# A change to a kernel

A Trainium2 kernel in Tile. Each change is traced through the code before it is run; then its result is given, and at the end why.

## The inputs

From the reference program:

~~~python
D_MODEL = 1024
BATCH = 1
SEQ = 256
DEPTH = 2
GRID_W = 64
CTX_LEN = 256
A_HEADS = 8
A_KV_HEADS = 2
A_HEAD_DIM = 64
A_WINDOW = 128
A_BLOCK = 128
ROPE_BASE = 10000.0
B_HEADS = 4
B_DK = 128
B_DV = 128
C_HEADS = 4
C_DK = 96
C_DV = 192
C_GATE_RANK = 16
C_GATE_TAU = 16.0
D_GROUPS = 4
D_GROUP_DIM = 64
CHUNK = 64
N_EXPERTS = 16
N_GROUPS = 4
E_PER_GROUP = N_EXPERTS // N_GROUPS
TOP_K = 2
D_FF = 512
N_EVEN = (DEPTH + 1) // 2
N_ODD = DEPTH // 2
A_Q = A_HEADS * A_HEAD_DIM
A_KV = A_KV_HEADS * A_HEAD_DIM
B_KW = B_HEADS * B_DK
B_VW = B_HEADS * B_DV
C_KW = C_HEADS * C_DK
C_VW = C_HEADS * C_DV
D_W = D_GROUPS * D_GROUP_DIM
IN_EVEN = A_Q + 2 * A_KV + 3 * B_KW + 2 * B_VW
MIX_EVEN = A_Q + B_VW
IN_ODD = 2 * C_KW + 2 * C_VW + 2 * C_GATE_RANK + D_W
MIX_ODD = C_VW + D_W
DEEPNORM_ALPHA = (2 * DEPTH) ** 0.25
DEEPNORM_BETA = (8 * DEPTH) ** -0.25
LN_EPS = 1e-5
NEG = -1e30
kernel_name = "hybrid_dit_swa_hgrn2_gla_fnet_moe"
_drawn_inputs = setup_inputs
def setup_inputs(seed: int = 0) -> dict:
    key = jax.random.key(seed)
    ks = jax.random.split(key, 24)
    f32 = jnp.float32
    D = D_MODEL
    def nrm(k, shape, scale):
        return jax.random.normal(k, shape, f32) * scale
    return {
        'x': nrm(ks[0], (BATCH, SEQ, D), 1.0),
        'c': nrm(ks[1], (BATCH, D), 1.0),
        'ctx': nrm(ks[2], (BATCH, CTX_LEN, D), 1.0),
        'c_ctx': nrm(ks[3], (D,), 1.0),
        'w_ada': nrm(ks[4], (DEPTH, D, 6 * D), 0.5 * D ** -0.5),
        'b_ada': nrm(ks[5], (DEPTH, 6 * D), 0.02),
        'ln_g': 1.0 + nrm(ks[6], (DEPTH, 2, D), 0.02),
        'ln_b': nrm(ks[7], (DEPTH, 2, D), 0.02),
        'w_in_even': nrm(ks[8], (N_EVEN, D, IN_EVEN), D ** -0.5),
        'attn_sink': nrm(ks[9], (N_EVEN, A_HEADS), 0.5),
        'hgrn_lb_logits': nrm(ks[10], (2, N_EVEN + 1, B_KW), 0.5),
        'hgrn_norm': 1.0 + nrm(ks[11], (N_EVEN, B_VW), 0.02),
        'w_out_even': nrm(ks[12], (N_EVEN, MIX_EVEN, D), DEEPNORM_BETA * MIX_EVEN ** -0.5),
        'w_in_odd': nrm(ks[13], (N_ODD, D, IN_ODD), D ** -0.5),
        'gla_gate_w': nrm(ks[14], (N_ODD, 2, C_GATE_RANK, C_KW), C_GATE_RANK ** -0.5),
        'gla_gate_b': nrm(ks[15], (N_ODD, 2, C_KW), 0.5),
        'gla_norm': 1.0 + nrm(ks[16], (N_ODD, C_VW), 0.02),
        'w_out_odd': nrm(ks[17], (N_ODD, MIX_ODD, D), DEEPNORM_BETA * MIX_ODD ** -0.5),
        'w_router': nrm(ks[18], (D, N_EXPERTS), D ** -0.5),
        'b_router': nrm(ks[19], (N_EXPERTS,), 0.01),
        'w_expert_gate': nrm(ks[20], (DEPTH, N_EXPERTS, D, D_FF), D ** -0.5),
        'w_expert_up': nrm(ks[21], (DEPTH, N_EXPERTS, D, D_FF), D ** -0.5),
        'w_expert_down': nrm(ks[22], (DEPTH, N_EXPERTS, D_FF, D), DEEPNORM_BETA * D_FF ** -0.5),
    }
def setup_inputs(seed=0):
    import zlib
    import numpy as np
    out = dict(_drawn_inputs(seed))
    spreads = {}
    factors = {'ctx': 3.476,
     'c_ctx': 2.684,
     'b_ada': 2.959,
     'attn_sink': 8.0,
     'hgrn_lb_logits': 3.048,
     'hgrn_norm': 33.391,
     'gla_gate_w': 5.016,
     'gla_gate_b': 3.971,
     'gla_norm': 45.571}
    for name, (base, spread) in spreads.items():
        noise = np.random.default_rng([zlib.crc32(name.encode()), seed]).standard_normal(out[name].shape)
        drawn = base * np.exp(spread * noise) if base else spread * noise
        out[name] = __import__('jax').numpy.asarray(drawn.astype(out[name].dtype))
    for name, factor in factors.items():
        out[name] = (out[name] * factor).astype(out[name].dtype)
    return out
~~~

## The kernel

This version passes the check below. Parts that the changes do not touch are left out, as marked.

~~~python
from contextlib import ExitStack, contextmanager
import numpy as np
import concourse.bass as bass
import concourse.tile as tile
from concourse import mybir
from concourse._compat import with_exitstack
FP = mybir.dt.float32
FR = mybir.dt.float32r
BF = mybir.dt.bfloat16
I32 = mybir.dt.int32
AF = mybir.ActivationFunctionType
OP = mybir.AluOpType
# ... lines 13 to 15 left out
D = 1024
# ... lines 17 to 20 left out
NW = 3
NX = 9
NR = 2 + NX + NW
NE_ = 4
DEPTH = 3
SEQ = [4 * (i % 4) + i // 4 for i in range(NE)]
def _consts():
# ... lines 28 to 30 left out
    def add(name, a):
# ... lines 32 to 37 left out
        parts.append(b)
# ... lines 39 to 66 left out
    same = (a // 64) == (b // 64)
# ... lines 68 to 105 left out
def hybrid_dit_kernel(ctx: ExitStack, tc: tile.TileContext, *aps, dbg=None, stop=99):
# ... lines 107 to 115 left out
    def pool(stack, name, bufs=1, side="left"):
        return stack.enter_context(tc.tile_pool(name=name, bufs=bufs, side=side, reuse_waits="tile"))
    cp = ctx.enter_context(tc.tile_pool(name="cp", bufs=1))
    wp = ctx.enter_context(tc.tile_pool(name="wp", bufs=NW))
    small = ctx.enter_context(tc.tile_pool(name="small", bufs=2))
    adap = ctx.enter_context(tc.tile_pool(name="adap", bufs=2))
    rp = ctx.enter_context(tc.tile_pool(name="rp", bufs=1, side="right", reuse_waits="tile"))
# ... lines 123 to 169 left out
    def load_w(src, k, n, pool=wp):
# ... lines 171 to 193 left out
    def norm_cols(lr):
# ... lines 195 to 198 left out
        yield
# ... lines 200 to 202 left out
        yield
    bz = cp.tile([128, 512], FP, name="bz")
    nc.gpsimd.memset(bz, 0.0)
    def ada_load(l, j, ring=None):
        src = w_ada[l][:, j * 512:(j + 1) * 512]
        ws = []
        for q in range(2):
            w = ring.tile([128, 4, 512]) if ring else wp.tile([128, 4, 512], FP, name="w", tag="w")
            nc.sync.dma_start(w, src[q * 512:(q + 1) * 512, :].rearrange("(k p) n -> p k n", p=128))
            ws.append(w)
        return ws, (l, j)
    def ada_part(ld):
        ws = ld[0]
# ... lines 216 to 222 left out
    def ada_col(l, j, ld=None):
        sb = adap.tile([128, 512], FP, name="adas", tag="adas")
        nc.scalar.copy(sb, ada_part(ld or ada_load(l, j)))
        ps = trt()
        for f in range(4):
            nc.tensor.matmul(ps[:, 2 * f:2 * f + 2], sb[:, f * 128:(f + 1) * 128], C("sel2"), start=True, stop=True,
                             skip_group_check=True)
        o = cols[:, l, SLOT[j // 2], (j % 2) * 4:(j % 2) * 4 + 4, :]
        nc.vector.tensor_tensor(o, ps[:, 0:8].rearrange("p (f r) -> p f r", r=2),
                                bcol[:, l, j, :, None].to_broadcast([128, 4, 2]), op=OP.add)
    def ada_row(l, j, dsts, add1=0.0, col=False, ld=None, bz_=None):
        ld = ld or ada_load(l, j)
# ... lines 235 to 239 left out
        yield
# ... lines 241 to 288 left out
    def ln_stats_act(a, junk):
# ... lines 290 to 293 left out
        nc.vector.tensor_scalar(mv[:, 1:2], sm[:, 0:1], -1.0 / D, None, op0=OP.mult)
        nc.vector.tensor_scalar(mv[:, 0:1], sm[:, 0:1], 1.0 / D, None, op0=OP.mult)
        nc.scalar.activation(junk, a, AF.Square, bias=mv[:, 1:2], accum_out=sm[:, 1:2])
        rstd_act(rs, sm[:, 1:2], 1.0 / D)
# ... lines 298 to 349 left out
    def affine_rows(p, l, i):
        g = p.tile([128, D], FP, name=f"lng{l}{i}")
        b = p.tile([128, D], FP, name=f"lnb{l}{i}")
# ... lines 353 to 370 left out
        ws = p.tile(shp, FP, name="rw0", bufs=1)
# ... lines 372 to 476 left out
            V.tensor_tensor(jt, ge[:, :, 0:NU], ge[:, :, 1:NU + 1], op=OP.subtract)
            V.scalar_tensor_tensor(rk, rj, -64.0, rk, op0=OP.mult, op1=OP.add)
            V.tensor_tensor(R, C("iota")[:, None, :].to_broadcast([128, 2, 64]),
                            rk[:, :, None].to_broadcast([128, 2, 64]), op=OP.is_equal)
            last = n == NB - 1
            if last:
                ci = self.p.tile([1, 2, 16], I32, name="rci")
                for q, w_ in enumerate((32, 64)):
                    V.tensor_scalar(ci[:, q], ps[0:1, 16:32], float(w_ - 1), None, op0=OP.add)
                    V.tensor_scalar(self.cni[:, q], ci[:, q], 5 + q, None, op0=OP.logical_shift_right)
                V.tensor_reduce(self.cni[:, 2, 0:1], self.cni[:, 1], axis=AX.X, op=OP.max)
            if self.l:
                gates(g)
                f = g[:, :, None]
            else:
                f = C(f"tok{NB}").rearrange("p (i b) -> p i b", i=2)[:, :, b:b + 1]
            V.tensor_tensor(jt, jt, f.to_broadcast([128, 2, NU]), op=OP.mult)
            V.tensor_tensor(Cm, OH[:, :, :, None].to_broadcast([128, 2, 16, NU]),
                            jt[:, :, None, :].to_broadcast([128, 2, 16, NU]), op=OP.mult)
            if self.l:
                for j in range(NU):
                    for o in (0, 64):
                        for i in range(2):
                            nc.tensor.matmul(self.tps[o:o + 64, j * 16:j * 16 + 16], R[:, i], Cm[:, i, :, j],
                                             start=n == 0 and i == 0 and j == 0, stop=last and i == 1,
                                             skip_group_check=True, tile_position=(0, o))
                if last:
                    V.tensor_copy(self.gt, self.tps[:, 0:16 * NU].rearrange("p (u e) -> p u e", u=NU))
                return
            for o in range(2):
                for i in range(2):
                    nc.tensor.matmul(self.tps[o * 64:o * 64 + 64, 0:8 * NU], R[:, i],
                                     Cm[:, i].rearrange("p e j -> p (e j)")[:, o::2], start=n == 0 and i == 0,
                                     stop=last and i == 1, skip_group_check=True, tile_position=(0, o * 64))
            if last:
                V.tensor_scalar(self.io[:, 1], self.tps[:, 0:8 * NU], float(NONE), None, op0=OP.add)
                V.tensor_scalar(self.io[:, 0], self.io[:, 1], NONE | (self.NT - 1), None, op0=OP.bitwise_and)
            gates(self.pw[:, :, b])
    def chunk_att(at, kt, qq, nb, d):
        ap = mmt()
        av = ap.rearrange("p (b t) -> p b t", b=4)
        msk = C("ub" if d else "uf").bitcast(u32)
        rng = []
        for i in range(4):
            ps, c0 = i * 32, (i // 2) * 64
            if (i % 2 == 0) != (d == 1):
                rng.append((ps, c0, c0 + 64))
            else:
                rng.append((ps, ps, ps + 32))
        for b in range(nb):
            for ps, lo, hi in rng:
                nc.tensor.matmul(av[ps:ps + 32, b, lo:hi], kt[:, b, ps:ps + 32], qq[:, b, 1, lo:hi], start=True,
                                 stop=True, skip_group_check=True, tile_position=(0, ps))
        for ps, lo, hi in rng:
            nc.vector.copy_predicated(at[ps:ps + 32, :, lo:hi],
                                      msk[ps:ps + 32, None, lo:hi].to_broadcast([32, nb, hi - lo]),
                                      av[ps:ps + 32, 0:nb, lo:hi])
    ORDER = ([0, 1, 2, 3, 4, 5, 6, 7], [3, 2, 1, 0, 7, 6, 5, 4])
    def mixer0(s0, sr):
        win = w_in_even[0]
        sc2 = rp.tile([128, 2, D], FP, name="sc2", tag="m", bufs=2)
        sh2 = rp.tile([128, 2, D], FP, name="sh2", tag="m", bufs=2)
        mA = pool(s0, "mA")
        g1 = mA.tile([128, 2, D], FP, name="g1")
        sx = ExitStack()
        mC = pool(sx, "mC", side="right")
        hx = mC.tile([128, 8, 512], FP, name="hx")
        qT = mC.tile([128, 4, 512], FP, name="qT")
        sm = s0.enter_context(ExitStack())
        m0 = pool(sm, "m0")
        zx = m0.tile([128, 4, D], FP, name="zx")
        z = zx.rearrange("p (d c) (e n) -> p d (c e) n", d=2, e=2)
        hqT, hi = hx[:, 0:4], hx[:, 4:8]
        gate = m0.tile([128, 4, 512], FP, name="gate")
        kT2 = [m0.tile([128, 2, 512], FR, name=f"kT{i}") for i in range(2)]
        v = m0.tile([128, 4, 128], FP, name="v")
        mk = m0.tile([128, 2, 128], BF, name="mk")
        idb = m0.tile([128, 128], BF, name="idb")
        snk = m0.tile([128, 8], FP, name="snk")
        def fill0():
# ... lines 557 to 562 stand in the diff
            xn, xT = zx, hx
            m2 = pool(sa, "m2", 2)
            sq_ = sa.enter_context(ExitStack())
            mq = pool(sq_, "mq0")
            att_c[0] = mq.tile([128, n1 - n0], FP, name="att_c")
            nc.scalar.dma_start(xn[:, 2:4, :], x[0].rearrange("(b p) n -> p b n", p=128))
            lds = [ada_load(0, j) for j in (2, 0)]
            nc.scalar.dma_start(xn[:, 0:2, :], ctxin[0].rearrange("(b p) n -> p b n", p=128))
            lds += [ada_load(0, j) for j in (3, 1)]
            for n, b in enumerate((2, 3, 0, 1)):
                normalize(xn[:, b, :], xn[:, b, :])
                xn_transpose(xT, xn[:, b, :], b)
                if n < 2:
                    ada_col(*lds[n][1], lds[n])
            modulate_split(0, xT, up, range(4))
            for ld in lds[2:]:
                ada_col(*ld[1], ld)
            wt = split_w(m2, win[:, 512:768], 8, 256)
            nc.sync.dma_start(att_c[0], cst_d[:, n0:n1])
            modulate_split(0, xT, up, range(4, 8))
            if "uT0" in dbg:
                ud = m1.tile([128, 8, 512], FP, name="ud")
                nc.vector.tensor_tensor(ud, up[0].bitcast(FP), up[1].bitcast(FP), op=OP.add)
                dump("uT0", ud)
            if stop < 1:
                return None
            row_bcast(snk, attn_sink[0:1, :])
            def feat(wt, o, dst_fn):
                ps = mmt()
                mm3(ps, lambda i, k: wt[i][:, k, o:o + 128], lambda i, k: up[i][:, k, :], 8)
                dst_fn(ps)
            def toks(wt, n, o, dst_fn, bp):
                ps = mmt()
                for i2 in range(2):
                    b = bp * 2 + i2
                    mm3(ps[:, i2 * n:(i2 + 1) * n], lambda i, k: up[i][:, k, b * 128:(b + 1) * 128],
                        lambda i, k: wt[i][:, k, o:o + n], 8)
                dst_fn(ps[:, 0:2 * n].rearrange("p (b n) -> p b n", b=2), bp)
            def rope(t):
                ps = trt()
                nc.tensor.matmul(ps[:, 0:256], C("perm"), t, start=True, stop=True)
                r = mq.tile([128, 256], FP, name="rot", tag="rot")
                nc.vector.tensor_tensor(r, ps[:, 0:256], C("sin"), op=OP.mult)
                nc.vector.tensor_tensor(t, t, C("cos"), op=OP.mult)
                nc.vector.tensor_tensor(t, t, r, op=OP.add)
            def low_bound():
                lr = mz.tile([4, 512], FP, name="lr")
                nc.scalar.dma_start(lr, lbl.rearrange("d i n -> (d i) n"))
                yield
                lt = trt()
                for q in range(4):
                    nc.tensor.transpose(lt[:, q * 4:q * 4 + 4], lr[:, q * 128:(q + 1) * 128], ident[0:4, 0:4])
                lc = mz.tile([128, 4, 2, 2], FP, name="lc")
                nc.vector.tensor_copy(lc, lt[:, 0:16].rearrange("p (q d i) -> p q d i", q=4, d=2))
                lm = mz.tile([128, 4, 2], FP, name="lm")
                nc.vector.tensor_tensor(lm, lc[:, :, :, 0], lc[:, :, :, 1], op=OP.max)
                for i in range(2):
                    nc.vector.tensor_tensor(lc[:, :, :, i], lc[:, :, :, i], lm, op=OP.subtract)
                nc.scalar.activation(lc, lc, AF.Exp)
                nc.vector.tensor_tensor(lm, lc[:, :, :, 0], lc[:, :, :, 1], op=OP.add)
                nc.vector.reciprocal(lm, lm)
                nc.vector.tensor_tensor(lm, lm, lc[:, :, :, 0], op=OP.mult)
                yield
                for d in range(2):
                    lp = mmt()
                    for q in range(4):
                        nc.tensor.matmul(lp[:, q * 128:(q + 1) * 128], lm[:, q, d:d + 1].to_broadcast([128, 128]), ident,
                                         start=True, stop=True, skip_group_check=True)
                    nc.scalar.copy(lb[:, d, :], lp)
                yield
            fl = fill0()
            kT = qT[:, 3, :]
            feat(wt, 0, lambda ps: nc.scalar.copy(kT, ps))
            rope(kT[:, 256:512])
            for kv in range(2):
                for hf in range(2):
                    nc.scalar.copy(kT2[0][hf * 64:hf * 64 + 64, kv, :], kT[kv * 64:kv * 64 + 64, :])
                for hf in range(2):
                    ks = slice(kv * 64, kv * 64 + 64)
# ... lines 642 to 703 left out
        with ExitStack() as sb:
            m2 = pool(sb, "m4", 2)
            tc.keep_in_program_order(nc.scalar.preload_act_table_set("natural_log_exp_and_others"))
            def att_scores(b, kv, rsum):
                W = 256 if b < 2 else 512
# ... lines 709 to 720 left out
                for g in range(4):
                    hh = kv * 4 + g
                    sp = mmt()
                    for i in range(2):
                        nc.tensor.matmul(sp[:, 0:W], Q[:, g, :], kT2[i][:, kv, 0:W], start=i == 0,
# ... lines 726 to 730 left out
                    nc.vector.tensor_reduce(nm[:, g:g + 1], sp[:, 0:W], axis=AX.X, op=OP.max)
                    nc.vector.tensor_scalar(nm[:, g:g + 1], nm[:, g:g + 1], snk[:, hh:hh + 1], -1.0, op0=OP.max,
                                            op1=OP.mult)
                    nc.scalar.activation(P[:, g, 0:W], sp[:, 0:W], AF.Exp, bias=nm[:, g:g + 1],
# ... lines 735 to 740 left out
            def att_values(b, Ps, ops):
                nk = 2 if b < 2 else 4
                for kb in range(nk):
                    pts = []
                    for kv in range(2):
# ... lines 746 to 749 left out
                        pts.append(m2.tile([128, 512], FP, name="pts", tag="pts", bufs=3))
# ... lines 751 to 755 left out
            def attention():
                for b in (2, 3, 0, 1):
                    rsum = m2.tile([128, 4, 2], FP, name="rsum", tag="rsum")
                    Ps = []
                    for kv in range(2):
                        Ps.append(att_scores(b, kv, rsum[:, :, kv]))
                        yield
# ... lines 763 to 774 left out
                    yield
            def hgrn(hd):
                hc = slice(hd * 128, hd * 128 + 128)
                qh, ats, Ss = [], [], []
                for d in range(2):
# ... lines 780 to 817 left out
                    yield
                    at = m2.tile([128, 4, 128], FP, name="at", tag="at")
# ... lines 820 to 835 left out
                    qh.append(qq)
                    ats.append(at)
                    Ss.append(S)
                    if d:
                        nc.vector.tensor_tensor(at, at, ats[0], op=OP.add)
                    yield
# ... lines 842 to 866 left out
                yield
            def side():
                for n in range(4):
                    next(fl, None)
                    yield
                router_prep(0, 2, m2)
                for _ in attention():
                    yield
                for _ in fl:
                    yield
# ... lines 877 to 898 left out
        for n in range(4):
            w = wp.tile([128, 8, 256], FP, name="w", tag="w")
# ... lines 901 to 909 left out
            wos.append(wo)
# ... lines 911 to 914 left out
        hx, hc = (rh.tile([128, 2, D], FP, name=n, tag=n) for n in ("hx", "hc"))
# ... lines 916 to 920 left out
        u_d = dr.tile([512, D], FP, name="u_d0")
        hT = wp.tile([128, 2, 8, 128], FP, name="w", tag="w")
        ub = wp.tile([128, 2, D], FP, name="w", tag="w")
        junk = po.tile([128, D], BF, name="junk")
# ... lines 925 to 943 left out
    def mixer1(s0, sr, h, rh, hc, y_d, pw, g2s, pre, ring):
# ... lines 945 to 954 left out
        def cols_w(o, n, ws=None):
# ... lines 956 to 965 left out
        with ExitStack() as sa:
            m1 = pool(sa, "n1")
            lnr = [m1.tile([128, D], FP, name=f"lnr{i}") for i in range(2)]
            gnb = m1.tile([128, 768], FP, name="gnb1")
            def y_load(b):
                yk = rp.tile([128, 2, D], FP, name="yk", tag="m", bufs=2)
# ... lines 972 to 975 left out
            def block(b, yk):
# ... lines 977 to 981 left out
                yield
                nc.vector.tensor_tensor(y, y, g2s[r], op=OP.mult)
                nc.vector.scalar_tensor_tensor(hb, hb, ALPHA, y, op0=OP.mult, op1=OP.add)
                yield
                scale_shift(hb, hb, lnr[0], lnr[1], ln_stats(hb))
                yield
# ... lines 988 to 991 left out
                yield
                xT = m1.tile([128, 8, 128], FP, name="xT1", tag="xT1", bufs=2)
                for q in range(2):
# ... lines 995 to 1006 left out
                    yield
                split(up[0][:, :, bs], up[1][:, :, bs], xT)
                yield
            def blocks(ba, bb, skew):
                ga, gb = block(ba, y_load(ba)), block(bb, y_load(bb))
                for _ in range(skew):
                    next(ga)
                    yield
                for _ in ga:
                    next(gb)
                    yield
                for _ in gb:
                    yield
            wt = cols_w(1568, 256, pre)
            for i in range(2):
                nc.sync.dma_start(lnr[i], (ln_g, ln_b)[i][0, 1:2, :].to_broadcast([128, D]))
# ... lines 1023 to 1048 left out
        free = hc.rearrange("p b n -> p (b n)")
# ... lines 1050 to 1060 left out
        g12 = rp.tile([128, 2, D], FP, name="g2", tag="g2")
        g2, g1 = g12[:, 0], g12[:, 1]
        IT = 1.0 / 16
        def kvr_w(i):
            o = 296 * i
            wt = cols_w(384 + o, 296)
            for b in range(4):
                toks(wt, 296, b, lambda ps, b: (nc.scalar.copy if b % 2 else nc.vector.tensor_copy)(
                    kvr[:, b, o:o + 296], ps))
                yield
        def decays():
# ... lines 1072 to 1075 left out
            for d in range(2):
                for b in (2, 3, 0, 1):
# ... lines 1078 to 1084 left out
                    yield
        def z_cols():
            wt = cols_w(2336, 256)
            for b in (2, 3):
                toks(wt, 256, b, lambda ps, b: nc.vector.tensor_copy(zz[:, b - 2, :], ps))
                yield
        def fourier():
            dft = wp.tile([128, _DFT.shape[1]], FP, name="w", tag="w")
            nc.sync.dma_start(dft, dft_d)
            for fc in range(2):
# ... lines 1095 to 1104 left out
                yield
        def gla(hd):
# ... lines 1107 to 1114 left out
            for d in range(2):
# ... lines 1116 to 1139 left out
                yield
# ... lines 1141 to 1143 left out
                yield
# ... lines 1145 to 1148 left out
                for n in range(7):
# ... lines 1150 to 1162 left out
                    if n in (3, 6):
                        yield
                qh.append(qq)
                ats.append(at)
                Ss.append(S)
# ... lines 1168 to 1186 left out
            for b in range(2):
                nc.vector.scalar_tensor_tensor(og[:, b, vc], ops[:, b * 192:(b + 1) * 192], rr[:, b:b + 1],
                                               gate[:, b, vc], op0=OP.mult, op1=OP.mult)
            yield
        def weave(*gens):
            gens = list(gens)
            while gens:
                for g in list(gens):
                    if next(g, gens) is gens:
                        gens.remove(g)
        def both(*gens):
            for g in gens:
                yield from g
        def ada_g():
            for j, t in ((4, g1), (5, g1), (10, g2), (11, g2)):
                yield from ada_row(1, j, [("rowc", t)])
                yield
        def prep():
            router_prep(1, 1, m2)
            yield
        for _ in kvr_w(3):
            pass
        weave(both(kvr_w(0), kvr_w(1)), decays())
        weave(gla(0), gla(3), both(kvr_w(2), z_cols()))
        weave(gla(1), gla(2), both(fourier(), ada_g(), prep()))
        mix = [rp.tile([128, 8, 256], FR, name=f"mix1{i}", tag="m", bufs=2) for i in range(2)]
        for k in range(6):
            tp = trt()
            for b in range(2):
                nc.tensor.transpose(tp[:, b * 128:(b + 1) * 128], og[:, b, k * 128:(k + 1) * 128], ident)
            split(mix[0][:, k, :], mix[1][:, k, :], tp[:, 0:256])
        fm_ = fm.rearrange("p (c n) -> p c n", c=2)
        split(mix[0][:, 6:8, :], mix[1][:, 6:8, :], fm_)
        if "mixT1" in dbg:
            mx = m2.tile([128, 8, 256], FP, name="mx1", bufs=1)
            nc.vector.tensor_tensor(mx, mix[0].bitcast(FP), mix[1].bitcast(FP), op=OP.add)
            dump("mixT1", mx)
        sm.close()
        wr_ = pool(sr, "wr1", side="right")
        ring.slots += [lambda sh, dt: wr_.tile(sh, dt, name="wx", tag="w", bufs=NE_)] * NE_
        ring.load_more(NE_)
        po = pool(s0, "po1")
        wos = []
        for n in range(4):
            w = load_w(w_out_odd[0][:, n * 256:(n + 1) * 256], 8, 256)
            wo = [po.tile([128, 8, 256], FR, name=f"wo1{i}", tag=f"wo{i}", bufs=4) for i in range(2)]
            split(wo[0], wo[1], w)
            wos.append(wo)
        lnr = affine_rows(po, 1, 0)
        hT = wp.tile([128, 2, 8, 128], FP, name="w", tag="w")
        rt = Router(1, 2, pool(s0, "rt1", 2))
        def first(n, b):
            bs, hb = slice(n * 128, n * 128 + 128), h[b]
            out_proj(h, b, lambda i, k: mix[i][:, k, bs], wos, g1, po)
            h_transpose(hT[:, n], hb)
            rt.logits(n, 0, hT[:, n])
            st = ln_stats(hb, True)
            scale_shift(hb, hb, *lnr, st)
            t = rt.normed(n, 0, st)
            return n, b, hb, ln_stats(hb, True), t
        uh, ul = (p.tile([128, 2, D], FR, name=f"u{i}", tag=t) for i, (p, t) in enumerate(((rh, "hc"), (wr_, "ul"))))
        def second(n, b, hb, st, t):
            rt.choose(n, n, 0, st, t)
            nb = small.tile([128, 1], FP, name="nb", tag="nb")
            nc.vector.scalar_tensor_tensor(nb, st[0], -1.0, st[1], op0=OP.mult, op1=OP.mult)
            for i in range(2):
                cs = slice(i * 512, i * 512 + 512)
                u = po.tile([128, 512], FP, name="opt", tag="opt", bufs=2)
                nc.scalar.activation(u, hb[:, cs], AF.Identity, bias=nb, scale=st[1])
                split(uh[:, n, cs], ul[:, n, cs], u)
        for a in [first(n, b) for n, b in enumerate((2, 3))]:
            second(*a)
        return g2, g1, rt, uh, ul
    class Ring:
        def __init__(self, l):
            self.l, self.slots, self.n, self.loads, self.W = l, [], 0, [], {}
            self.todo = []
            for e, before in zip(SEQ + [None], [None] + SEQ):
                self.todo += [(e, i, q) for i in range(2) for q in range(2) if e is not None]
# ... lines 1266 to 1275 stand in the diff
        def load_more(self, n, after=None):
            for e, i, q in self.todo[:n]:
                src = (w_gate, w_up, w_down)[i][self.l, e]
                k, m = (4, 512) if i < 2 else (2, 1024)
                w = self.tile([128, k, m])
                ins = nc.sync.dma_start(w, src[q * k * 128:(q + 1) * k * 128, :].rearrange("(k p) n -> p k n", p=128))
                self.loads.append(ins)
                for a in [after] + self.loads[-1 - DEPTH:-DEPTH]:
                    if a is not None:
                        tc.add_manual_dep(ins.ins, a.ins.name,
                                          mybir.DependencyInfo(mybir.DependencyClass.Sync, mybir.DependencyReason.DATA),
                                          reason="a short queue of loads")
                self.W.setdefault(e, []).append(w)
            del self.todo[:n]
    def zeros(ps, zb):
        nc.tensor.matmul(ps, zb, zb[:, None, :].to_broadcast([128, ps.shape[1] // 128, 128]), start=True, stop=True)
    def mid(hs, hp):
        nc.scalar.activation(hs, hp[0:64, :], AF.Silu)
        nc.vector.tensor_tensor(hs, hs, hp[64:128, :], op=OP.mult)
    def hpose(p, tp, hs, tag, o=0):
        r = hs.shape[0]
        for k in range(4):
            nc.tensor.transpose(tp[:, k * r:(k + 1) * r], hs[:, k * 128:(k + 1) * 128], ident[o:o + r, o:o + r])
        hT = p.tile([128, 4, r], FP, name="hT", tag=tag, bufs=1)
        nc.vector.tensor_copy(hT, tp[:, 0:4 * r].rearrange("p (k t) -> p k t", k=4))
        return hT
    def up(hp, xT, ws):
        for k in range(8):
            for i in range(2):
                nc.tensor.matmul(hp[i * 64:i * 64 + 64, :], xT(k), ws[2 * i + k // 4][:, k % 4, :],
                                 start=k == 0, stop=k == 7, skip_group_check=True, tile_position=(0, i * 64))
    def down(yp, hT, ws):
        for k in range(4):
            for n in range(2):
                nc.tensor.matmul(yp[n * 64:n * 64 + 64, :], hT[:, k, :],
                                 ws[4 + k // 2][:, k % 2, n * 512:(n + 1) * 512],
                                 start=k == 0, stop=k == 3, skip_group_check=True, tile_position=(0, n * 64))
    POOL, PE, ACT, DVE = (mybir.EngineType.Pool, mybir.EngineType.PE, mybir.EngineType.Activation,
                          mybir.EngineType.DVE)
    def moe0(s0, u_d, rt, ring):
        NT, NU, cni, io = rt.NT, rt.NU, rt.cni, rt.io
# ... lines 1317 to 1324 stand in the diff
        y_d = dr.tile([2 * NT, D], FP, name="y_d")
        xg = [xp_.tile([128, D], FP, name=f"xg{i}") for i in range(3)]
        xo_ = xp_.tile([128, D], FP, name="xo")
        xo = [xo_[0:64, :], xo_[64:128, :]]
        hs2 = [yo[64:128, i * 512:(i + 1) * 512] for i in range(2)]
        yss = [xp_.tile([128, D], FP, name=f"ys{i}") for i in range(2)]
        dc = xp_.tile([64, 2, 1], I32, name="dc")
        bzs = [xp_.tile([128, 512], FP, name=f"bz{i}") for i in range(2)]
        for i, t in enumerate(bzs):
            nc.vector.memset(t, 0.0)
            nc.scalar.dma_start(t[0:2, :], b_ada[0:1, (10 + i) * 512:(11 + i) * 512].to_broadcast([2, 512]))
        for t in xg + [xo_, yo] + yss:
# ... lines 1337 to 1343 stand in the diff
            return (trt if turn[0] % 2 else act)()
        def count(e, *engines):
            return nc.values_load(cni[0:1, 0, e:e + 1], engines=engines,
                                  skip_runtime_bounds_check_because="a count of at most NT tokens, for branches only")
        with ExitStack() as es:
            e2p = pool(es, "e4p0", 2)
            def gather(t, col):
                return nc.gpsimd.indirect_dma_start(out=t, out_offset=None, in_=u_d[:, :],
                                                    in_offset=bass.IndirectOffsetOnAxis(ap=col, axis=0),
                                                    bounds_check=NT - 1, oob_is_err=False)
            def scatter(ys, dcol):
                nc.gpsimd.indirect_dma_start(out=y_d[:, :],
                                             out_offset=bass.IndirectOffsetOnAxis(ap=dcol, axis=0),
                                             in_=ys, in_offset=None, bounds_check=2 * NT - 1, oob_is_err=False)
            def xpose(xt):
                xT = e2p.tile([128, 8, 128], FP, name="xT", tag="xT")
                for q in range(2):
                    xp = trt()
                    for k in range(4):
                        kk = q * 4 + k
                        nc.tensor.transpose(xp[:, k * 128:(k + 1) * 128], xt[:, kk * 128:(kk + 1) * 128], ident)
                    (nc.vector.tensor_copy if q else nc.scalar.copy)(xT[:, q * 4:q * 4 + 4, :],
                                                                    xp.rearrange("p (k t) -> p k t", k=4))
                return [xT[:, :, 0:64], xT[:, :, 64:128]]
            def chunks(xT):
                return lambda k: xT[:, k, :]
            def rows_out(ys, yp):
                for n in range(2):
                    ns, rs_ = slice(n * 512, n * 512 + 512), slice(n * 64, n * 64 + 64)
                    (nc.vector.tensor_copy if n else nc.scalar.copy)(ys[:, ns], yp[rs_, :])
            NP = NU // 2
            def gathers(n):
                e = SEQ[n]
                return gather(xg[n % 3], io[:, 0, e * NP:e * NP + 1])
            def gather3(n):
                e = SEQ[n]
                with tc.If(count(e, POOL) > 4):
                    gather(xo[n % 2], io[0:64, 0, e * NP + 1:e * NP + 2])
            def scatters(e, ys):
                scatter(ys, io[:, 1, e * NP:e * NP + 1])
                with tc.If(count(e, POOL) > 4):
                    scatter(yo[0:64, :], io[0:64, 1, e * NP + 1:e * NP + 2])
            def unit_up(m, ws):
                xp = act()
                xT2 = e2p.tile([128, 8, 64], FP, name="xT2", tag="xT2", bufs=1)
                for k in range(8):
                    nc.tensor.transpose(xp[:, k * 64:(k + 1) * 64], xo[m][:, k * 128:(k + 1) * 128],
                                        ident[m * 64:m * 64 + 64, m * 64:m * 64 + 64])
                nc.vector.tensor_copy(xT2, xp.rearrange("p (k t) -> p k t", k=8))
                hp2 = bank()
                up(hp2, chunks(xT2), ws)
                mid(hs2[m], hp2)
            def unit_down(m, ws):
                hT2 = hpose(e2p, bank(), hs2[m], "hT2", 64)
                yp2 = bank()
                down(yp2, hT2, ws)
                rows_out(yo[0:64, :], yp2)
            def first_up(n, xT, nu):
                ws = W[SEQ[n]]
                hp = [mmt() for _ in range(2)]
                hs = e2p.tile([128, 512], FP, name="hs", tag="hs", bufs=2)
                zeros(hp[1], zb)
                up(hp[0], chunks(xT[0]), ws)
                with tc.If(nu > 2):
                    up(hp[1], chunks(xT[1]), ws)
                    with tc.If(nu > 4):
                        unit_up(n % 2, ws)
                for j in range(2):
                    mid(hs[j * 64:j * 64 + 64, :], hp[j])
                return hs
            def then_down(n, hT, nu):
                e = SEQ[n]
                ws = W.pop(e)
                ys = yss[n % 2]
                yp = [mmt() for _ in range(2)]
                down(yp[0], hT[0], ws)
                rows_out(ys[0:64, :], yp[0])
                with tc.If(nu > 2):
                    down(yp[1], hT[1], ws)
                    rows_out(ys[64:128, :], yp[1])
                    with tc.If(nu > 4):
                        unit_down(n % 2, ws)
                scatters(e, ys)
                load_more(6)
            def large():
                with tc.If(nc.values_load(cni[0:1, 2, 0:1], min_val=1, max_val=NU) > 3):
# ... lines 1430 to 1438 stand in the diff
                                unit_up(0, ws)
                                unit_down(0, ws)
                                scatter(yo[0:64, :], dc[:, 1])
                            unit(1, slice(e * NP + 1, e * NP + 2))
                            with tc.If(nv > 4):
                                with tc.For_i(2, NP, 1) as jv:
# ... lines 1445 to 1451 stand in the diff
            for n in range(NE + 1):
                before = hs
                if n < NE:
                    if n + 2 < NE:
                        gathers(n + 2)
                    if n + 1 < NE:
                        gather3(n + 1)
                    nus[n] = count(SEQ[n], PE, ACT, DVE)
                    hs = first_up(n, xTs.pop(0), nus[n])
                if n:
                    hT = hpose(e2p, bank(), before, "hT")
                    hT = [hT[:, :, 0:64], hT[:, :, 64:128]]
                if n + 1 < NE:
                    xTs.append(xpose(xg[(n + 1) % 3]))
# ... lines 1466 to 1477 stand in the diff
            for ld in lds[2:]:
                ada_col(*ld[1], ld)
        return y_d, [g2[:, 0], g2[:, 1]], pre
    def moe1(s0, us, ul, rt, g2, ys, ring):
        NT, NU, cni, r1, gt = rt.NT, rt.NU, rt.cni, rt.r1, rt.gt
        NB = len(us)
        nx = NX + 1 - len(ring.slots)
        wx = pool(s0, "wx1")
        ring.slots += [lambda sh, dt: wx.tile(sh, dt, name="wx", tag="w", bufs=nx)] * nx
        ring.slots += [lambda sh, dt: rp.tile(sh, dt, name="wm", tag="m", bufs=2)] * 2
        ring.slots += [lambda sh, dt: wp.tile(sh, dt, name="w", tag="w")] * NW
        W, load_more = ring.W, ring.load_more
        ep = pool(s0, "e3p1")
        zb = ep.tile([128, 128], BF, name="zb")
        nc.vector.memset(zb, 0.0)
        io1 = ep.tile([128, 64], FP, name="io1")
        nc.vector.tensor_scalar(io1, C("iota"), 1.0, None, op0=OP.add)
        Y = ep.tile([128, 2, D], FR, name="Y")
        load_more(nx + 2 + NW)
        accs = [[mmt() for _ in range(2)] for _ in us]
        turn = [0]
        def bank():
            turn[0] += 1
            return (trt if turn[0] % 2 else act)()
        def select(sel, e0, step, j=0):
            r = r1[:, :, e0::step] if step else r1[:, :, e0:e0 + 1]
            shp = [128, NB, r.shape[2], 64]
            if j:
                for b in range(NB):
                    nc.vector.tensor_scalar(sel[:, b, 0], io1, float(64 * j), r1[:, b, e0:e0 + 1], op0=OP.add,
                                            op1=OP.is_equal)
            else:
                nc.vector.tensor_tensor(sel, io1[:, None, None, :].to_broadcast(shp), r[:, :, :, None].to_broadcast(shp),
                                        op=OP.is_equal)
        def columns(ps, k, sel):
            for b in range(NB):
                for i, u in enumerate((us[b], ul[b])):
                    nc.tensor.matmul(ps, u[:, k * 128:(k + 1) * 128], sel[:, b].rearrange("p e s -> p (e s)"),
                                     start=b == 0 and i == 0, stop=b == NB - 1 and i == 1, skip_group_check=True)
        with ExitStack() as es:
            e2p = pool(es, "e4p1")
            def half_group(sel, q):
                xT = e2p.tile([128, 4, 256], FP, name="xT", tag="xT", bufs=3)
                for c in range(2):
                    ps = bank()
                    for i in range(2):
                        columns(ps[:, i * 256:(i + 1) * 256], q * 4 + c * 2 + i, sel)
                    for i in range(2):
                        k = q * 4 + c * 2 + i
                        s1, s0_ = cols[:, 1, 3, k, 0:1], cols[:, 1, 2, k, 0:1]
                        o, src = xT[:, c * 2 + i, :], ps[:, i * 256:(i + 1) * 256]
                        if i:
                            nc.scalar.activation(o, src, AF.Identity, bias=s0_, scale=s1)
                        else:
                            nc.vector.tensor_scalar(o, src, s1, s0_, op0=OP.mult, op1=OP.add)
                return xT
            def seats(sel):
                ps = bank()
                wT = e2p.tile([128, 2, 256], FR, name="wT", tag="wT", bufs=2)
                for m in range(2):
                    for b in range(NB):
                        s = sel[:, b, 2 * m:2 * m + 2].rearrange("p e s -> p (e s)").bitcast(FP)
                        nc.tensor.transpose(ps[:, m * 256 + b * 128:m * 256 + (b + 1) * 128], s, ident)
                nc.vector.tensor_copy(wT, ps.rearrange("p (m t) -> p m t", m=2))
                return wT
            def group(g):
                sel = e2p.tile([128, NB, 4, 64], FR, name="sel", tag="sel")
                select(sel, g, 4)
                a = half_group(sel, 0)
                yield
                b = half_group(sel, 1)
                G[g] = a, b, seats(sel)
                yield
            def row_out(y, yp, e, j, n):
                rs_ = slice(n * 64, n * 64 + 64)
                nc.vector.scalar_tensor_tensor(y, yp[rs_, :], gt[rs_, j, e:e + 1], g2[rs_, n * 512:(n + 1) * 512],
                                               op0=OP.mult, op1=OP.mult)
            def parts(halves=(slice(0, D),)):
                for cs in halves:
                    split(Y[:, 0, cs], Y[:, 1, cs], ys[:, cs])
# ... lines 1558 to 1609 left out
            for n in range(NE + 1):
                if n < NE:
                    e = SEQ[n]
                    ws = W[e]
# ... lines 1614 to 1630 left out
                if n:
                    e = SEQ[n - 1]
                    ws = W.pop(e)
                    o = (n - 1) % 2 * 64
                    y = ys[o:o + 64, :]
# ... lines 1636 to 1649 left out
                    load_more(6)
            in_order(start, (PE, ACT, DVE))
            with tc.If(nc.values_load(cni[0:1, 2, 0:1], min_val=1, max_val=NU) > 2):
                for e in range(NE):
                    nv = nc.values_load(cni[0:1, 1, e:e + 1], min_val=0, max_val=NU)
                    with tc.If(nv > 2):
                        ring.todo.extend((e, i, q) for i in range(3) for q in range(2))
                        load_more(6)
                        ws = W.pop(e)
# ... lines 1659 to 1678 left out
    with ExitStack() as s0:
        ring = Ring(1)
        g2, g1, rt, uh, ul = mixer1(s0, sr, h, rh, hc, y_d, rt.pw, g2, pre, ring)
    with ExitStack() as s0:
        accs, last = moe1(s0, *([u[:, b, :] for b in range(2)] for u in (uh, ul)), rt, g2, g1, ring)
        lnr = ring.tile([128, 2, D])
        for i, eng in enumerate((nc.sync, nc.scalar)):
            eng.dma_start(lnr[:, i, :], (ln_g, ln_b)[i][1, 1:2, :].to_broadcast([128, D]))
# ... lines 1687 to 1694 left out
        m1, r1 = ln_stats_act(h1, pc.tile([128, D], BF, name="junk"))
# ... lines 1696 to 1708 left out
def kernel(**inputs):
# ... lines 1710 to 1714 left out
    for name, a in feed:
        arrays[f"in_{name}_dram"] = a
        args.append(nc.dram_tensor(f"in_{name}_dram", a.shape, mybir.dt.from_np(a.dtype), kind="ExternalInput").ap())
    args.append(nc.dram_tensor("out_0_dram", (1, 256, 1024), FP, kind="ExternalOutput").ap())
# ... lines 1719 to 1722 left out
~~~

## The check

Each version is built for the chip and then run in the instruction-level simulator with its race detector on. The run must end, and the outputs must be finite and agree with the reference within bounds. A version can fail by a data race, a semaphore race, a deadlock, NaN or inf, wrong values, a read of memory that it has not written, or a refusal by the build. The simulator fills memory that was never written with NaN and refuses most reads of bytes that still belong to an earlier tile. Tile gives a tile its slot at its first write; tiles of one tag take their slots in the order in which the code first writes them, while other ready work may be reordered; a deadlock over slots is found when the kernel is built.

## Change 1, to the kernel above

~~~diff
--- before.py
+++ after.py
@@ -557,6 +557,9 @@
             rc = ("rowc", "rowx")
             for j, t, add1 in ((4, g1, 0.0), (5, g1, 0.0), (6, sh2, 0.0), (7, sh2, 0.0), (8, sc2, 1.0), (9, sc2, 1.0)):
                 yield from ada_row(0, j, [(rc[r], t[:, r]) for r in range(2)], add1, j // 2 in SLOT)
+            for j in (6, 7, 8, 9):
+                ada_col(1, j)
+                yield
         with ExitStack() as sa:
             m1 = pool(sa, "m1")
             up = [m1.tile([128, 8, 512], FR, name=f"uT{i}") for i in range(2)]
@@ -1266,10 +1269,10 @@
                 self.todo += [(before, 2, q) for q in range(2) if before is not None]
         @contextmanager
         def others(self, n):
-            kept, self.slots, self.n = (self.slots, self.n), [self.slots[(self.n + i) % len(self.slots)]
+            kept, self.W, self.slots, self.n = (self.W, self.slots, self.n), {}, [self.slots[(self.n + i) % len(self.slots)]
                                                               for i in range(len(self.slots) - n)], 0
             yield
-            self.slots, self.n = kept
+            self.W, self.slots, self.n = kept
         def tile(self, shape, dt=FP):
             self.n += 1
             return self.slots[(self.n - 1) % len(self.slots)](shape, dt)
@@ -1317,8 +1320,8 @@
         nx = NX - len(ring.slots)
         wx = pool(s0, "wx0")
         ring.slots += [lambda sh, dt: wx.tile(sh, dt, name="wx", tag="w", bufs=nx)] * nx
+        ring.slots += [lambda sh, dt: wp.tile(sh, dt, name="w", tag="w")] * NW
         ring.slots += [lambda sh, dt: rp.tile(sh, dt, name="wm", tag="m", bufs=2)] * 2
-        ring.slots += [lambda sh, dt: wp.tile(sh, dt, name="w", tag="w")] * NW
         W, load_more = ring.W, ring.load_more
         xp_ = pool(s0, "e3p0")
         yo = xp_.tile([128, D], FP, name="yo")
@@ -1337,7 +1340,7 @@
             nc.gpsimd.memset(t, 0.0)
         zb = xp_.tile([128, 128], BF, name="zb")
         nc.vector.memset(zb, 0.0)
-        load_more(nx)
+        load_more(nx - 1)
         turn = [0]
         def bank():
             turn[0] += 1
@@ -1430,9 +1433,9 @@
                     for e in range(NE):
                         nv = nc.values_load(cni[0:1, 1, e:e + 1], min_val=0, max_val=NU)
                         with tc.If(nv > 3):
-                            ring.todo.extend((e, i, q) for i in range(3) for q in range(2))
+                            ring.todo[:0] = [(e, i, q) for i in range(3) for q in range(2)]
                             load_more(6)
-                            ws = W.pop(e)
+                            ws = ring.W.pop(e)
                             def unit(o, col):
                                 nc.vector.tensor_copy(dc, io[o * 64:o * 64 + 64, :, col])
                                 gather(xo[0], dc[:, 0])
@@ -1445,7 +1448,10 @@
                                     for o in range(2):
                                         unit(o, bass.ds(jv + e * NP, 1))
             nus = {}
-            load_more(2 + NW, [gathers(n) for n in range(2)][0])
+            f = [gathers(n) for n in range(2)][0]
+            with ring.others(nx - 1):
+                large()
+            load_more(3 + NW, f)
             gather3(0)
             xTs = [xpose(xg[0])]
             hs = None
@@ -1466,12 +1472,8 @@
                 if n:
                     then_down(n - 1, hT, nus[n - 1])
             g2 = rp.tile([128, 2, D], FP, name="g2", tag="g2")
-            lds = [ada_load(l, j, ring) for l, j in ((0, 10), (0, 11), (1, 2), (1, 0))]
-            with ring.others(8):
-                large()
-            lds += [ada_load(1, j, ring) for j in (3, 1)]
+            lds = [ada_load(l, j, ring) for l, j in ((0, 10), (0, 11), (1, 2), (1, 0), (1, 3), (1, 1))]
             pre = [load_w(w_in_odd[0][q * 512:(q + 1) * 512, 1568:1824], 4, 256) for q in range(2)]
-            lds += [ada_load(1, j, ring) for j in (6, 7, 8, 9)]
             for ld, bz_ in zip(lds, bzs):
                 for _ in ada_row(*ld[1], [(("rowc", "rowx")[r], g2[:, r]) for r in range(2)], ld=ld, bz_=bz_):
                     pass
~~~

### Trace

1. The diff, in order.
 - `fill0` gains `ada_col(1, j)` for j = 6..9. It touches wp tag "w", adap, an `mmt` bank, a `trt` bank and `cols[:, 1]`.
 - `others` now also swaps `self.W` for an empty dict.
 - `moe0` puts the NW wp slots before the two rp "m" slots.
 - The first load becomes `load_more(nx - 1)`.
 - `large` prepends its six loads to `todo` and pops from `ring.W`.
 - `large()` moves before the expert loop, under `ring.others(nx - 1)`, and is followed by `load_more(3 + NW, f)`.
 - The tail holds six ada loads instead of ten.

2. `ada_col(1, j)` in `fill0`: do all its operands exist? `ada_load` writes two wp tiles and `ada_part` reads them at once. The sum goes to an adas tile, then through four matmuls to `ps[:, 0:8]`, then by VectorE to `cols[:, 1, SLOT[j // 2], ...]`. Each matmul has start and stop, so nothing accumulates across them. The old tail made the same four column writes with the same function. `bcol` is filled in lines left out. The columns are written earlier than before, and layer 1's `half_group` is among their readers. The wp tiles are consumed within the call, so they cannot pin the pool.

3. `others` and W: does the main loop lose its weights? `W, load_more = ring.W, ring.load_more` binds the original dict before the swap. Inside the context `load_more` fills `self.W`, and `ring.W.pop(e)` pops that same dict. The restore returns the original object, which `first_up` reads as `W[SEQ[n]]`. With `todo[:0] = [...]`, `load_more(6)` takes exactly the six prepended entries, and the normal queue keeps its order. This closes.

4. Slot arithmetic. NX = 9, NW = 3, and NR = 2 + 9 + 3 = 14. Let s be the number of slots that the ring has on entry, so nx = 9 - s. After the additions there are s + nx + 3 + 2 = 14 slots. Indices up to 8 are earlier slots and wx, 9..11 are wp, and 12..13 are rp "m". The old code issued nx and then 2 + NW = 5, that is 14 loads when the s entry slots were already loaded. The new code issues nx - 1 and then 6, again 14. On that basis `ring.n` is 8 when `ring.others(nx - 1)` is entered, whatever s is.

5. What is s? `nx = NX - len(ring.slots)` allows for entry slots. Layer 1 prints the pattern: `ring.slots += [...wr_.tile...] * NE_` with NE_ = 4, then `ring.load_more(NE_)`. Corresponding layer 0 lines, if any, are left out. The printed subtraction points to a nonzero s, most naturally 4, but does not prove it. Both cases are run below.

6. Case s = 4: nx = 5 and `load_more(4)` brings n to 8. Indices 0..3 hold the gate and up weights of `SEQ[0]`, and indices 4..7 hold the next four loads. `ring.others(4)` builds `self.slots[(8 + i) % 14]` for i = 0..9, which is indices 8, 9, 10, 11, 12, 13, 0, 1, 2, 3. Only 4..7 are withheld, though eight loads are unread.

7. `large` by hand in that case. Its Python loop is `for e in range(NE)`, so all 16 experts are traced whatever the counts.
 - e = 0: six tiles at indices 8..13. These are one wx (the fifth of five), three wp and two rp. All can be had once mixer0's tiles are released.
 - e = 1: the positions are 6, 7, 8, 9, 0, 1, so the indices are 0, 1, 2, 3, 8, 9. The first four ask the entry pool for tiles five to eight of a tag that would have NE_ = 4 buffers.
 Can those four be freed? The tiles there are `W[SEQ[0]]`, read by `up(hp[0], chunks(xT[0]), ws)` in `first_up(0, ...)`. That call comes after `large()` in program order, and the If blocks of `large` are scheduled as units. The load waits for a release whose readers stand behind the block that contains the load. That is a cycle.

8. Does a runtime count avoid it? The slot is assigned when the kernel is built, and the If body is built unconditionally. The cycle would be found at build, on every input.

9. Case s = 0: nx = 9 and `load_more(8)` fills 0..7. `others(8)` gives indices 8..13, exactly six, and each expert reuses those six after its own readers finish. The wx request recurs while eight wx tiles are held, so it needs a free-pool choice. The old tail needed the same: at n = 104 the index is 104 % 14 = 6, and `large` cycled wx tiles while the ada loads held others. No cycle here.

10. Manual dependencies. `load_more(3 + NW, f)` links its loads to `self.loads[-4]`, which for the first three lies inside a conditional block of `large`. The old `large` already linked each If body's load to one in the preceding If body. `f` is the gather of trip 0, issued before `large`, so it does not wait on these loads.

11. Data in `large`. It uses `xo[0]`, `dc`, `yo` and `hs2[0]`, memset earlier. `gather3(0)` writes `xo[0]` afterwards as a tracked access. The threshold nv > 3 means more than 192 tokens and covers later units, while the main loop covers units up to the third. Their rows in `y_d` differ, so the order does not change values.

12. The tail. 96 expert loads leave n % 14 = 12. Six ada loads take 12 tiles at indices 12, 13, 0..9, that is two rp, nine entry/wx and one wp. The two `pre` tiles take the other two wp buffers, for 3 of 3. Nothing is over-subscribed, and the swapped slot order makes this fit. `zip(lds, bzs)` still takes (0,10) and (0,11), and `lds[2:]` covers layer 1 columns 2, 0, 3, 1, with 6..9 done in `fill0`.

13. Weighing. Every place closes except the count in `ring.others(nx - 1)`. It withholds only what moe0 loaded, while the ring must also keep anything loaded before entry. With the four entry slots that the `NX - len(ring.slots)` form suggests, the second expert of `large` asks for slots whose readers come later, a build-time cycle. With no entry slots the version holds, and the riskiest access is then the wx reuse, closed by the six-slot count. The deciding lines are left out, and the printed form favours the deadlock.

Verdict before the run: it deadlocks (chance of passing: 32 in 100).

### Result

The version deadlocked.

~~~text
DeadlockException: Deadlock detected!
Tile wx_4495 (needed by I-4479, BassTileConditionalBlock from kernel.py::1432) is waiting for a slot of tag 'w' of pool 'wx0' (bufs=9); only 8 of that tag's slots are held (by wx_4440, wx_4442, wx_4444, wx_4446, wx_4448, wx_4450, wx_4452, wx_4454), but this control-flow block can't start until as many are free as its body uses.
If the tiles on a line above must be live at the same time, raise bufs= for their tag or give some of them another tag.
  line 1721, in kernel: with tile.TileContext(nc) as tc:
~~~

## Trying a fix

The message says the outer conditional block of `large`, entered at line 1432, needs a `wx0` slot of tag 'w'; eight of nine are held and one is too few for its body. So nx is 9: `load_more(nx - 1)` fills ring indices 0..7, and `ring.others(nx - 1)` leaves 8..13, whose index 8 is wx. All 16 experts draw from it. The eight holders are read by `first_up` and later trips, behind the block that moving `large()` put first. Step 9 counted one expert's tile and missed the block's reservation. The repair must take wx out of the body, yet keep six live tiles per expert. Three wp and two rp "m" give five; rp tag "g2", equally large and next written in the tail, gives the sixth without a new pool.

~~~diff
--- before.py
+++ after.py
@@ -1341,5 +1341,5 @@
         zb = xp_.tile([128, 128], BF, name="zb")
         nc.vector.memset(zb, 0.0)
-        load_more(nx - 1)
+        load_more(nx)
         turn = [0]
         def bank():
@@ -1450,7 +1450,8 @@
             nus = {}
             f = [gathers(n) for n in range(2)][0]
-            with ring.others(nx - 1):
+            with ring.others(nx):
+                ring.slots.append(lambda sh, dt: rp.tile(sh, dt, name="g2", tag="g2"))
                 large()
-            load_more(3 + NW, f)
+            load_more(2 + NW, f)
             gather3(0)
             xTs = [xpose(xg[0])]
~~~

Nine loads hold all wx slots, and the body uses only indices 9..13 plus "g2", six tiles that nothing in the expert loop pins. The restored ring then issues five loads, 14 in total as before. [128, 4, 512] and [128, 2, 1024] both equal the size of `g2`, so space stays. Risks are a left-out holder of tag "g2", and the manual dependencies of loads after `large` on loads inside its conditional blocks. Chance of passing: 70 in 100.

The patched version passed the check.

The run confirms that with no wx tile in the body of `large` the block is built and the outputs agree; the patched version was not run on a chip. The patch cures the fault for the check. It gives up the tail's free use of tag "g2", whose write now also waits for `large`. That the tag is free then rests on left-out lines. "The repair must take wx out of the body" is too strong: fewer preloads were not tried.

## Why change 1 failed

The rule comes from the message: this control-flow block, which first writes its own tiles of the tag, starts only when as many slots of that tag are free as its body uses. Before the change `large()` stood after the expert loop. The readers of every expert tile were then ahead of it, and the ada loads that held six wx tiles likely could be read without the block. How many slots the body needs is not printed.

On a chip. The build stops while the instructions are being ordered, so no program exists and nothing reaches a chip.

The trace in hindsight. The outcome was right, but the cause was reached in the wrong case. Step 7 decided it: its principle, a block waiting for slots whose readers stand behind it, fits the failure.

Step 5, "most naturally 4", is false: the count is 0. It was a guess over left-out lines, and steps 6 and 7 rest on it.

Step 9 worked the true case and ended "No cycle here". That is false: one free wx slot was too few for the block. It also said "The old tail needed the same". There six wx were held by ada loads, likely readable without the block.

Step 13, "With no entry slots the version holds", is false for the same reason. Its "Every place closes except the count in `ring.others(nx - 1)`" is false too: with nothing loaded at entry that count withholds all eight loads, and what did not close was the block's need for wx slots.

Step 11 counts `dc` among the tiles "memset earlier". No memset of `dc` is printed; `unit` writes it with `tensor_copy` before it is read. This had no part in the failure.

Step 10 looked at the manual dependencies between the loads of `large` and those around it. The patched version keeps them in one `self.loads` list and passes, so they were not a second fault for the check.

To carry over. When a control-flow block that allocates from a rotating tag is moved ahead of the readers of tiles already held in that tag, compare the free slots with what the whole block uses, not with what one inner body uses. Check also whether the holders can release before the block runs.
